# A change to a kernel

A Trainium2 kernel in raw Bass. Each change is traced through the code before it is run; then its result is given, and at the end why.

## The inputs

From the reference program:

~~~python
D_MODEL = 1024
BATCH = 1
SEQ = 512
DEPTH = 2
HEAD_DIM = 64
N_DIFF = 4
DIFF_V = 2 * HEAD_DIM
N_FOX = 8
N_SB = 8
N_BRANCH = 3
D_FF = 2816
Q_BLOCK = 128
EPS = 1e-6
SUBLN_EPS = 1e-5
A_QK = N_DIFF * 2 * HEAD_DIM
W_A = N_DIFF * DIFF_V
W_B = N_FOX * HEAD_DIM
W_C = N_SB * HEAD_DIM
IN_SIZES = (A_QK, A_QK, W_A, W_B, W_B, W_B, N_FOX, W_C, W_C, W_C, N_BRANCH * D_MODEL)
N_IN = 9 * 512 + N_FOX + N_BRANCH * D_MODEL
kernel_name = "hybrid_diff_fox_stickbreak_macaron"
_drawn_inputs = setup_inputs
def setup_inputs(seed: int = 0) -> dict:
    key = jax.random.key(seed)
    ks = jax.random.split(key, 24)
    f32 = jnp.float32
    def nrm(k, shape, fan_in):
        return jax.random.normal(k, shape, f32) * fan_in ** -0.5
    def gain(k, shape):
        return 1.0 + 0.05 * jax.random.normal(k, shape, f32)
    return {
        "x": jax.random.normal(ks[0], (BATCH, SEQ, D_MODEL), f32),
        "ffn1_norm": gain(ks[1], (DEPTH, D_MODEL)),
        "ffn1_w1": nrm(ks[2], (DEPTH, D_MODEL, D_FF), D_MODEL),
        "ffn1_w3": nrm(ks[3], (DEPTH, D_MODEL, D_FF), D_MODEL),
        "ffn1_w2": nrm(ks[4], (DEPTH, D_FF, D_MODEL), D_FF),
        "mix_norm": gain(ks[5], (DEPTH, D_MODEL)),
        "w_in": nrm(ks[6], (DEPTH, D_MODEL, N_IN), D_MODEL),
        "forget_bias": jax.random.uniform(ks[7], (DEPTH, N_FOX), f32, 1.0, 4.0),
        "diff_lq1": 0.1 * jax.random.normal(ks[8], (DEPTH, HEAD_DIM), f32),
        "diff_lk1": 0.1 * jax.random.normal(ks[9], (DEPTH, HEAD_DIM), f32),
        "diff_lq2": 0.1 * jax.random.normal(ks[10], (DEPTH, HEAD_DIM), f32),
        "diff_lk2": 0.1 * jax.random.normal(ks[11], (DEPTH, HEAD_DIM), f32),
        "diff_subln": gain(ks[12], (DEPTH, DIFF_V)),
        "proj_a": nrm(ks[13], (DEPTH, W_A, D_MODEL), W_A),
        "proj_b": nrm(ks[14], (DEPTH, W_B, D_MODEL), W_B),
        "proj_c": nrm(ks[15], (DEPTH, W_C, D_MODEL), W_C),
        "w_out": nrm(ks[16], (DEPTH, D_MODEL, D_MODEL), D_MODEL),
        "ffn2_norm": gain(ks[17], (DEPTH, D_MODEL)),
        "ffn2_w1": nrm(ks[18], (DEPTH, D_MODEL, D_FF), D_MODEL),
        "ffn2_w3": nrm(ks[19], (DEPTH, D_MODEL, D_FF), D_MODEL),
        "ffn2_w2": nrm(ks[20], (DEPTH, D_FF, D_MODEL), D_FF),
        "final_norm": gain(ks[21], (D_MODEL,)),
    }
def setup_inputs(seed=0):
    import zlib
    import numpy as np
    out = dict(_drawn_inputs(seed))
    spreads = {}
    factors = {'diff_lq1': 3.531, 'diff_lk2': 3.203}
    for name, (base, spread) in spreads.items():
        noise = np.random.default_rng([zlib.crc32(name.encode()), seed]).standard_normal(out[name].shape)
        drawn = base * np.exp(spread * noise) if base else spread * noise
        out[name] = __import__('jax').numpy.asarray(drawn.astype(out[name].dtype))
    for name, factor in factors.items():
        out[name] = (out[name] * factor).astype(out[name].dtype)
    return out
~~~

## The kernel

This version passes the check below. Parts that the changes do not touch are left out, as marked.

~~~python
from contextlib import ExitStack, contextmanager
import math
import numpy as np
import concourse.bass as bass
from concourse import mybir
F32 = mybir.dt.float32
F32R = mybir.dt.float32r
BF16 = mybir.dt.bfloat16
F16 = mybir.dt.float16
ACT = mybir.ActivationFunctionType
ALU = mybir.AluOpType
AX_X = mybir.AxisListType.X
P = 128
D_MODEL, SEQ, DEPTH, D_FF = 1024, 512, 2, 2816
HEAD = 64
N_DIFF, N_FOX, N_SB = 4, 8, 8
EPS, SUBLN_EPS = 1e-6, 1e-5
ND = D_MODEL // P
# ... lines 19 to 25 left out
UNIT = 8
SLOTS = 3
QK_TILES = 18
RAWS = SLOTS + 1
# ... lines 30 to 41 left out
PIECES = 7
# ... lines 43 to 49 left out
V_COLS = 3 * 2 * SEQ
GAINS = 3 * DEPTH + 1
P_GAIN = 0
P_SUBLN = P_GAIN + GAINS * ND
P_FB = P_SUBLN + DEPTH
P_WF = P_FB + DEPTH
P_END = P_WF + DEPTH * ND * N_FOX
C_IDENT, C_ONES, C_SEL = 0, P, 2 * P
# ... lines 58 to 64 stand in the diff
GROUPS = (LATE[:4], LATE[4:8])
PLAIN_DOWN = (0, 1, *range(2, NF - 2, 2), *LATE[8:-1], NF - 2, NF - 1)
# ... lines 67 to 70 left out
LANDINGS = tuple(1 + DEPTH * (2 * (UP_UNITS // RAWS + DOWN_UNITS // RAWS) + HEAD_UNITS * NT // SLOTS + TAIL_UNITS // SLOTS
# ... lines 72 to 81 left out
    def next(self, n=1):
        self.n += n
        return self.n
class Counts:
    def __init__(self, eng, sems):
        self.eng = eng
        self.reg, self.more, self.base = {}, {}, {}
        for s in sems:
            self.reg[s] = eng.alloc_register(f"count_{len(self.reg)}_{eng.engine}".replace(".", "_"))
            eng.reg_mov(self.reg[s], 0)
            self.more[s], self.base[s] = 0, 0
    def value(self, sem, ahead=0):
        if self.base[sem] is None:
            self.base[sem] = self.eng.snap(self.reg[sem])
        return self.base[sem] + (self.more[sem] + ahead)
    def skip(self, sem, n=1):
        self.more[sem] += n
    def next(self, sem, n=1):
        self.more[sem] += n
        return self.value(sem)
    def peek(self, sem, n=1):
        return self.value(sem, n)
    def fold(self):
        for s, n in self.more.items():
            if n:
                self.eng.reg_add(self.reg[s], self.reg[s], n)
            self.more[s] = 0
            self.base[s] = None
    def read(self):
        for s in self.reg:
            self.base[s] = None
    @contextmanager
    def turns(self, first, last):
        self.fold()
        with self.eng.Fori(first, last) as i:
            self.read()
            yield i
            self.fold()
        self.read()
def trunk(nc, x, stream, params, lambdas, const, const_r, const_b, out):
    ctx = ExitStack()
    with ctx:
        def sb(name, cols, dt=F32):
            return ctx.enter_context(nc.sbuf_tensor(name, [P, cols], dt))
# ... lines 126 to 130 left out
        QK = 2 * O_LO
        PT_HI = QK + QK_TILES * SEQ
        PT_LO = PT_HI + PT_SIZE
        AREA = PT_LO + PT_SIZE
# ... lines 135 to 140 left out
        w_hi = sb("w_hi", PIECES * SEQ, F32R)
        w_lo_whole, w_lo = sb_two("w_lo", PIECES * SEQ)
        rstd = sb("rstd", SEQ)
        area_whole, area = sb_two("area", AREA)
        v_area_whole, v_area = sb_two("v_area", V_COLS)
        o_rest = w_raw[:, SLOTS * UNIT * P:SLOTS * UNIT * P + SEQ]
        o_whole = w_raw[:, SLOTS * UNIT * P + SEQ:RAWS * UNIT * P]
        scratch, scratch_r = sb_two("scratch", 8 * SEQ)
        bias_l = w_lo_whole[:, (PIECES - 1) * SEQ:]
        base_l = sb("base_l", SEQ, F16)
# ... lines 151 to 156 stand in the diff
        stat = sb("stat", 24)
        ident, ones = (cst[:, c:c + P] for c in (C_IDENT, C_ONES))
        def g_hi(f):
            return area[:, f * 2 * SEQ:f * 2 * SEQ + SEQ]
        def g_lo(f):
            return area[:, f * 2 * SEQ + SEQ:(f + 1) * 2 * SEQ]
        def half(hd):
            return slice(hd * HEAD, (hd + 1) * HEAD)
# ... lines 165 to 172 left out
        def k_bias(branch, hd):
            return qk_tile(branch * 8 + 6 + hd)
        run_rounded = q_rest(0, 0)
# ... lines 176 to 180 left out
        def tile(k):
            return scratch[:, k * SEQ:(k + 1) * SEQ]
# ... lines 183 to 192 left out
        def token_sum(which, k, tail=False):
# ... lines 194 to 204 left out
        def whole(which, k, tail=False):
# ... lines 206 to 257 left out
        def piece_source(n, units, tail=False):
            if n == 2:
                return third_place(tail)
            which, part = ((0, 0), (1, 0), None, (0, 1), (0, 0), (0, 1), (1, 1))[n]
# ... lines 262 to 278 left out
            return tile((7, 2, 3)[k])
        def first_square(d):
# ... lines 281 to 286 stand in the diff
            return w[:, (k * UNIT + b) * P:(k * UNIT + b + 1) * P]
        def sem(name):
            return ctx.enter_context(nc.semaphore(name))
# ... lines 290 to 294 left out
        const_set = sem("const_set")
        zeros_set = sem("zeros_set")
        landed = [sem(f"landed{k}") for k in range(RAWS)]
        sum_set = sem("sum_set")
        snap_set = sem("snap_set")
        w_hi_set = sem("w_hi_set")
        w_set = sem("w_set")
        unit_done = sem("unit_done")
        vec_done = sem("vec_done")
        act_done = sem("act_done")
        pads_set = sem("pads_set")
# ... lines 306 to 311 stand in the diff
        rstd_set = sem("rstd_set")
        gate_in = sem("gate_in")
        gate_out = sem("gate_out")
        hid_set = sem("hid_set")
        g_hi_set = sem("g_hi_set")
        g_set = sem("g_set")
        g_part_set = sem("g_part_set")
        lam_in = sem("lam_in")
        lam_out = sem("lam_out")
# ... lines 321 to 326 stand in the diff
        qk_hi_set = sem("qk_hi_set")
        qk_set = sem("qk_set")
# ... lines 329 to 338 left out
        beta_set = sem("beta_set")
# ... lines 340 to 358 left out
        block = ctx.enter_context(nc.Block())
        @block.sync
        def _(sp):
# ... lines 362 to 456 left out
            for k in range(SLOTS):
                sp.wait_ge(landed[k], 16 * LANDINGS[k])
        @block.gpsimd
        def _(pool):
            pool.memset(area[:, 0:SEQ].bitcast(F32), 0.0).then_inc(warm_set, 1)
            pool.memset(masks[:, P:MASK_ZEROS + (NQ - 1) * P], 0.0).then_inc(zeros_set, 1)
            for layer in range(DEPTH):
                pool.wait_ge(forget_mm, layer + 1)
                pool.memset(q_rest(2, 0)[half(1), :].bitcast(F32), 0.0).then_inc(pads_set, 1)
                pool.wait_ge(pads_set, 4 * layer + 1)
                pool.memset(q_rest(2, 1)[half(0), :].bitcast(F32), 0.0).then_inc(pads_set, 1)
                for n, part in enumerate((PT_HI, PT_LO)):
                    pool.wait_ge(pads_set, 4 * layer + 2 + n)
                    zeros = area[:, part + PT_OFF[-1] - P:part + PT_OFF[-1]]
# ... lines 471 to 477 stand in the diff
                pe.matmul(dst, hi, x_hi, start=start, stop=False, **kw)
                pe.matmul(dst, hi, x_lo, start=False, stop=False, **kw)
                return pe.matmul(dst, lo, x_hi, start=False, stop=stop, **kw)
            def u(k):
                return u_hi[:, k * SEQ:(k + 1) * SEQ], u_lo[:, k * SEQ:(k + 1) * SEQ]
            def u_unit(bank, k, part=(0, UNIT), first=False):
                if part[0] == 0:
                    pe.wait_ge(w_set, c.next(w_set))
                for b in range(*part):
                    if first:
                        pe.wait_ge(u_set, c.next(u_set))
# ... lines 489 to 497 stand in the diff
                    at = (n if at_place is None else at_place) * SEQ + k * P
                    last = three(dst, w_hi[:, at:at + P], w_lo[:, at:at + P], *x(k), start=start and k == 0,
                                 stop=k == 3, skip_group_check=True)
                last.then_inc(unit_done, 1)
            def hidden_pair(s, first=False):
                pe.wait_ge(hid_set, c.next(hid_set, 2 if first else 1))
                pair(banks(s), first)
            def pair(of, first=False, tail=False):
                both, late, across = (half_bank(b) for b in of)
                product(0, both, lambda k: tokens(FIRST, k), True)
                if first:
                    pe.wait_ge(u_set, c.next(u_set, 4))
                product(1, across, lambda k: token_sum(ACROSS, k, tail), True)
                pe.wait_ge(snap_set, c.next(snap_set))
                if first:
                    pe.wait_ge(u_set, c.next(u_set, 4))
                product(2, both, lambda k: token_sum(TURNED, k, tail), False)
                product(3, late, lambda k: tokens(SECOND_LATE, k), True)
                pe.wait_ge(snap_set, c.next(snap_set, 2))
                if first:
                    pe.wait_ge(u_set, c.next(u_set, 8))
# ... lines 519 to 532 left out
            def down_pair(n):
                of = down_banks(n % 2)
                first, second = (ps[:, b, :] for b in of[:2])
# ... lines 536 to 539 left out
                else:
                    pe.wait_ge(h_set, c.peek(h_set, 0))
                    c.skip(h_set, 2)
                def pieces_set():
                    if n == 0:
                        pe.wait_ge(g_part_set, c.next(g_part_set, 4))
# ... lines 546 to 551 left out
                pe.wait_ge(snap_set, c.next(snap_set))
# ... lines 553 to 555 left out
                product(3, first[:, left], lambda k: hidden_half(1, k, 0), False, place(3))
                pe.wait_ge(snap_set, c.next(snap_set, 2))
                pieces_set()
                product(4, sums, lambda k: hidden_sum(SECOND, k), False, place(4))
                product(5, first[:, right], lambda k: hidden_half(1, k, 1), False, place(5))
                pieces_set()
# ... lines 562 to 573 stand in the diff
                    u_unit(2 * f + 1, (2 * f + 1) % SLOTS).then_inc(unit_done, 1)
                hidden_pair(0, first=True)
                with c.turns(0, (NF - PLAIN - 1) // 2) as _i:
                    hidden_pair(1)
                    hidden_pair(0)
                c.skip(hid_set, 2)
                pe.wait_ge(rstd_set, c.next(rstd_set))
                for n in range(ND // 2):
# ... lines 582 to 593 stand in the diff
                pe.wait_ge(rows_set, c.next(rows_set))
                if hd == 0:
# ... lines 596 to 598 left out
                for i in range(NQ):
                    n, m = max(WIDE, (i + 1) * P), slice(i * P, (i + 1) * P)
                    dst = ps[:, SB0 + i, 0:n]
# ... lines 602 to 642 left out
            def stick_scores(hd):
# ... lines 644 to 646 left out
                for i in range(NQ):
                    n, m = max(WIDE, (i + 1) * P), slice(i * P, (i + 1) * P)
                    dst = ps[:, SB0 + i, 0:n]
# ... lines 650 to 654 left out
            def unit(k, first_block=0, end=UNIT, first=False, before=True):
                if first_block == 0 and (k > 1 or k == 0 and before):
                    pe.wait_ge(staged, c.next(staged, 1 if k else 2))
                last = u_unit(k % 2, k % SLOTS, (first_block, end), first)
                if end == UNIT:
                    last.then_inc(unit_done, 1)
# ... lines 661 to 673 left out
            def heads(before):
                if before:
                    rest_of_tile(unit)
                    unit(2)
                    turn_probs(0)
                    unit(3, 0, 3)
                    weighted_whole()
                    unit(3, 3, 5)
# ... lines 682 to 696 stand in the diff
                unit(4, 3, 6)
                turn_values(0)
                turn_probs(0)
                unit(4, 6)
                unit(5, 0, 4)
                weighted(2, 0, before)
# ... lines 703 to 760 left out
            def tail():
# ... lines 762 to 782 left out
                for d in range(2):
                    pe.wait_ge(h_set, c.next(h_set))
                    pe.wait_ge(w_set, c.next(w_set))
                    out_blocks(d, range(UNIT - 1))
                for d in range(2):
                    out_blocks(d, (UNIT - 1,)).then_inc(unit_done, 1)
                for d in range(2, ND):
                    pe.wait_ge(h_set, c.next(h_set))
                    pe.wait_ge(w_set, c.next(w_set))
                    out_blocks(d, range(UNIT)).then_inc(unit_done, 1)
                c.skip(tail_read, 12 + 5 * (ND // 2 - 1))
# ... lines 794 to 810 stand in the diff
            return stat[:, 8 + 4 * buf + i:9 + 4 * buf + i]
        def inverse(buf, i):
# ... lines 813 to 819 stand in the diff
            return prob[buf][:, Q_OFF[i]:Q_OFF[i] + (i + 1) * P]
        def kept_after(i):
            return prob[1][:, Q_OFF[i] + 1:Q_OFF[i] + (i + 1) * P + (i > 0)]
        def half_tile(hd):
            return ps[:, AUX, :].rearrange("p (j e) -> p j e", j=NQ)[:, :, hd * HEAD:(hd + 1) * HEAD]
        def half_val(branch, hd, part):
            at = HEAD * (hd ^ part)
# ... lines 827 to 833 stand in the diff
                return act.activation(dst, src, ACT.Copy)
            def split(k, after=1, raw=None, blocks=UNIT):
                raw = k if raw is None else raw
                if after:
                    act.wait_ge(unit_done, c.next(unit_done, after))
                act.wait_ge(landed[raw], c.next(landed[raw], 16))
                hi(w_hi[:, k * UNIT * P:(k * UNIT + blocks) * P], w_raw[:, raw * UNIT * P:(raw * UNIT + blocks) * P]
                   ).then_inc(w_hi_set, 1)
            def u_part(at, gain):
                act.activation(u_hi[:, bass.ds(at, SEQ)], h[:, bass.ds(at, SEQ)], ACT.Copy, scale=times(gain)
                               ).then_inc(u_hi_set, 1)
            def follow(at, gain):
# ... lines 846 to 851 stand in the diff
                act.activation(rstd[:], ps[:, 7, :], ACT.Ln, bias=cst[:, C_EPS:C_EPS + 1],
                               scale=1.0 / D_MODEL).then_inc(act_done, 1)
                act.wait_ge(act_done, c.next(act_done))
                act.activation(rstd[:], rstd[:], ACT.Exp, scale=-0.5).then_inc(rstd_set, 1)
            def silu(t):
                act.wait_ge(gate_in, c.next(gate_in))
                act.activation(t, t, ACT.Silu).then_inc(gate_out, 1)
            def hidden_hi(at):
                act.wait_ge(hid_set, c.next(hid_set))
                hi(area[:, bass.ds(at, SEQ)], area_whole[:, bass.ds(at + SEQ, SEQ)]).then_inc(g_hi_set, 1)
            def scaled(k, gain, tail=False):
                act.activation(whole(SCALED, k, tail), h_half(k, 1), ACT.Copy, scale=times(gain)).then_inc(u_hi_set, 1)
            def across_hi(k, tail=False):
                act.wait_ge(sum_set, c.next(sum_set))
                hi(token_sum(ACROSS, k, tail)[0], whole(DIFF, k, tail)).then_inc(u_hi_set, 1)
            def turned_sum_hi(k, tail=False):
                act.wait_ge(sum_set, c.next(sum_set, 1 if k else 5))
                hi(token_sum(TURNED, k, tail)[0], whole(OWN, k, tail)).then_inc(u_hi_set, 1)
            def all_sum_hi(k, tail=False):
                act.wait_ge(sum_set, c.next(sum_set))
                hi(token_sum(ALL, k, tail)[0], whole(LAST, k, tail)).then_inc(u_hi_set, 1)
# ... lines 873 to 937 left out
            def down_hi(n, at, gain):
# ... lines 939 to 969 left out
                act.wait_ge(unit_done, c.next(unit_done, 2))
# ... lines 971 to 973 left out
                follow(at, gain)
# ... lines 975 to 986 stand in the diff
                across_hi(3)
# ... lines 988 to 1025 left out
                c.fold()
                for n in range(ND // 2):
# ... lines 1028 to 1054 stand in the diff
                    src = tile(k % 2)[half(hd), :]
                    if which == 0:
                        hi(q_twice(branch, hd)[half(1 - hd), :], src)
                        last = hi(q_twice(branch, hd)[half(hd), :], src)
                    else:
                        last = hi(k_both(branch, hd)[half(hd), :], src)
                        if branch != 2:
                            last = hi(k_bias(branch, hd)[half(hd), :], src)
                last.then_inc(qk_hi_set, 1)
# ... lines 1064 to 1069 left out
            def turned_hi(j):
                if j == 0:
                    act.wait_ge(probs_turned, c.next(probs_turned))
                hi(keys(PT_HI, j), ps[:, SB0 + j, 0:(NQ - j) * P]).then_inc(pt_hi_set, 1)
# ... lines 1074 to 1123 left out
            def heads(t, before):
                if before:
# ... lines 1126 to 1131 left out
                    qk_hi(2, 2, 1)
                    output_square()
                    split(2)
# ... lines 1135 to 1151 stand in the diff
                turned_hi(0)
                turned_hi(1)
# ... lines 1154 to 1156 left out
                qk_hi(1, 0, 3, 2)
# ... lines 1158 to 1332 left out
            act.wait_ge(landed[0], c.next(landed[0], 16))
            hi(w_hi[:, 0:SEQ], w_raw[:, 0:SEQ]).then_inc(w_hi_set, 1)
            u_part(SEQ, P_GAIN + 1)
            hi(w_hi[:, SEQ:2 * SEQ], w_raw[:, SEQ:2 * SEQ]).then_inc(w_hi_set, 1)
# ... lines 1337 to 1341 left out
            act.activation(acc, h[:, 0:SEQ], ACT.Square).then_inc(acc_set, 1)
            for d in range(1, ND):
                if d >= 5:
                    act.wait_ge(acc_set, d - 3)
                act.activation(first_square(d), h[:, d * SEQ:(d + 1) * SEQ], ACT.Square).then_inc(sq_set, 1)
                if d == 4:
                    split(2, after=0)
            act.wait_ge(small_landed, 16 * 2)
            act.wait_ge(zeros_set, 1)
# ... lines 1351 to 1366 stand in the diff
            scored = Steps()
            def lo(dst, src, hi_part):
                return dve.tensor_tensor(dst, src, hi_part.bitcast(F32), ALU.subtract)
            def split(k, raw=None, blocks=UNIT):
                dve.wait_ge(w_hi_set, c.next(w_hi_set))
                at = slice(k * UNIT * P, (k * UNIT + blocks) * P)
                raw = k if raw is None else raw
                lo(w_lo[:, at], w_raw[:, raw * UNIT * P:(raw * UNIT + blocks) * P], w_hi[:, at]).then_inc(w_set, 1)
                c.skip(w_set)
            def u_part(at, gain):
                dve.wait_ge(u_hi_set, c.next(u_hi_set))
                dve.scalar_tensor_tensor(u_lo[:, bass.ds(at, SEQ)], h[:, bass.ds(at, SEQ)], times(gain),
                                         u_hi[:, bass.ds(at, SEQ)].bitcast(F32), ALU.mult, ALU.subtract
                                         ).then_inc(u_set, 1)
            def add_square(square):
# ... lines 1382 to 1387 stand in the diff
                dve.wait_ge(h_set, c.next(h_set))
                add_square(SQ)
                u_part(at, gain)
            def halved(at, bank):
                dve.tensor_tensor(tile(4), ps[:, bank, :], rstd[:], ALU.mult).then_inc(vec_done, 1)
                dve.wait_ge(vec_done, c.next(vec_done))
                dve.scalar_tensor_tensor(h[:, bass.ds(at, SEQ)], tile(4), 0.5, h[:, bass.ds(at, SEQ)],
                                         ALU.mult, ALU.add).then_inc(h_set, 1)
            def square():
                dve.wait_ge(h_set, c.next(h_set))
                add_square(SQ)
            def plain_gate(f):
                dve.wait_ge(unit_done, c.next(unit_done))
                dve.tensor_tensor(plain_tile(f), ps[:, 2 * f, :], rstd[:], ALU.mult).then_inc(gate_in, 1)
            def plain_up(f):
                dve.wait_ge(unit_done, c.next(unit_done))
                dve.wait_ge(gate_out, c.next(gate_out))
                at = f * (2 * SEQ) + SEQ
                dve.tensor_tensor(area_whole[:, at:at + SEQ], plain_tile(f), ps[:, 2 * f + 1, :], ALU.mult
                                  ).then_inc(hid_set, 1)
# ... lines 1408 to 1524 left out
            def hidden_sum_lo(which, k):
                hi_part, lo_part = hidden_sum(which, k)
# ... lines 1527 to 1553 left out
            def hidden_parts(which):
                dve.wait_ge(sum_set, c.value(sum_set))
                for k in range(4):
                    if which == FIRST:
                        hi_half, lo_half = hidden_half(0, k, 0)
                        lo(lo_half, hidden_whole(0, k, 0), hi_half).then_inc(g_part_set, 1)
                    else:
                        f = GROUPS[1][k]
                        at = f * 2 * SEQ + SEQ
                        lo(g_lo(f), area_whole[:, at:at + SEQ], g_hi(f)).then_inc(g_part_set, 1)
            def add_products(s, right, at):
                values = (gate_tile(s), tile(2 * s + 1))[right]
                dve.wait_ge(snap_set, c.next(snap_set, 1 if right else 3))
                if right:
                    dve.tensor_tensor(up_half(s, 1), up_half(s, 1), up_half(s, 0), ALU.add).then_inc(vec_done, 1)
                else:
                    dve.tensor_tensor(gate_half(s, 1), gate_half(s, 1), up_half(s, 1), ALU.add).then_inc(vec_done, 1)
                dve.wait_ge(vec_done, c.next(vec_done))
                dve.tensor_tensor(values, values, rstd[:], ALU.mult).then_inc(vec_done, 1)
                dve.wait_ge(vec_done, c.next(vec_done))
# ... lines 1574 to 1580 stand in the diff
                    piece_lo(m, units, DOWN, place(m))
                if n:
# ... lines 1583 to 1616 left out
                dve.wait_ge(unit_done, c.next(unit_done, 3 + PIECES))
                halved(at, down_banks(s)[0])
                if last:
                    square()
                    last_products(n, at + SEQ)
# ... lines 1622 to 1629 stand in the diff
                    u_part(at, gain)
                    split(2, 2 - 2 * s)
# ... lines 1632 to 1638 stand in the diff
                across(2, own + 2)
                across(3, own + 3)
                second(0, own + 4)
# ... lines 1642 to 1647 stand in the diff
                turned_sum(3, own + 3)
                split(0, raw=3)
# ... lines 1650 to 1661 left out
                dve.wait_ge(rstd_set, c.next(rstd_set))
# ... lines 1663 to 1691 left out
                pair_vec(0, PLAIN * (2 * SEQ), first=True)
# ... lines 1693 to 1695 left out
                    pair_vec(0, at + 2 * SEQ)
                pair_vec(1, (NF - 2) * (2 * SEQ))
# ... lines 1698 to 1738 stand in the diff
            def take(k, scale):
                if k >= 2:
                    dve.wait_ge(qk_set, c.peek(qk_set, 0))
                dve.wait_ge(unit_done, c.next(unit_done))
                dve.scalar_tensor_tensor(tile(k % 2), ps[:, k % 2, :], scale, rstd[:], ALU.mult, ALU.mult
                                         ).then_inc(staged, 1)
# ... lines 1745 to 1747 left out
            def qk_lo(branch, which, k):
                dve.wait_ge(qk_hi_set, c.next(qk_hi_set))
                for hd in range(2):
                    src = tile(k % 2)[half(hd), :]
                    if which == 0:
                        last = lo(q_rest(branch, hd)[half(hd), :], src, q_twice(branch, hd)[half(hd), :])
                    else:
                        last = lo(k_both(branch, hd)[half(1 - hd), :], src, k_both(branch, hd)[half(hd), :])
                last.then_inc(qk_set, 1)
                c.skip(qk_set)
# ... lines 1758 to 1854 left out
            def heads(t, layer, before):
                if before:
                    rest_of_tile(t, layer, take)
                    turned_lo(0)
                    turned_lo(1)
# ... lines 1860 to 1868 stand in the diff
                stick_runs(2)
                stick_weights(1)
                stick_runs(3)
                stick_weights(2)
# ... lines 1873 to 1878 stand in the diff
                turned_lo(0)
# ... lines 1880 to 1882 left out
                take(4, 1.0)
# ... lines 1884 to 1944 left out
            def plain_mix(n, bank, d, before, done=None):
                m, part = tile(4), tile(5)
# ... lines 1947 to 2015 left out
            def products_vec(p, mixed):
                d, last = 2 * p, p == ND // 2 - 1
                units = tail_raws(p + 1, 0)
                first, second = turn_banks(5 * p - 2), turn_banks(5 * p - 1)
# ... lines 2020 to 2052 left out
            def pair_mix(bank, gates, done, n=0, mixes=None):
                m, part = tile(6), tile(7)
# ... lines 2055 to 2151 left out
            for layer in range(DEPTH):
# ... lines 2153 to 2155 left out
                dve.tensor_scalar(lam[:, layer:layer + 1], lam[:, layer:layer + 1], -lam_init(layer), None,
                                  ALU.add).then_inc(vec_done, 1)
                dve.wait_ge(vec_done, c.next(vec_done))
                dve.tensor_scalar(lam[:, 2 + layer:3 + layer], par[:, P_SUBLN + layer:P_SUBLN + layer + 1],
                                  1.0 - lam_init(layer), None, ALU.mult).then_inc(vec_done, 1)
# ... lines 2161 to 2163 left out
            dve.wait_ge(w_hi_set, c.next(w_hi_set))
            lo(w_lo[:, 0:SEQ], w_raw[:, 0:SEQ], w_hi[:, 0:SEQ]).then_inc(w_set, 1)
            c.skip(w_set)
            u_part(SEQ, P_GAIN + 1)
            dve.wait_ge(w_hi_set, c.next(w_hi_set))
            lo(w_lo[:, SEQ:2 * SEQ], w_raw[:, SEQ:2 * SEQ], w_hi[:, SEQ:2 * SEQ])
            for k in range(1, 4):
                dve.wait_ge(x_landed[k], 16 * 2 if k == 3 else 16)
                u_part(2 * k * SEQ, P_GAIN + 2 * k)
                u_part((2 * k + 1) * SEQ, P_GAIN + 2 * k + 1)
            split(1)
            dve.wait_ge(acc_set, c.next(acc_set))
            for d in range(1, ND):
                add_square(first_square(d))
# ... lines 2178 to 2184 stand in the diff
            for d in range(ND):
                g = P_GAIN + 3 * DEPTH * ND + d
                dve.scalar_tensor_tensor(tile(d), h[:, d * SEQ:(d + 1) * SEQ], par[:, g:g + 1], rstd[:],
                                         ALU.mult, ALU.mult).then_inc(y_set, 1)
def constants():
# ... lines 2190 to 2197 left out
    for head in range(N_DIFF):
        c[:, C_SEL + N_FOX + head] = ((row == ALIBI_L) | (row == ALIBI_R)) * 2.0 ** (-8.0 * (head + 1) / N_DIFF)
    for g, sign in enumerate((-1, -1, 1, 1)):
        c[:, C_MASK + g] = sign * (group == g)
    c[:, C_EPS], c[:, C_EPS + 1] = EPS, SUBLN_EPS
    r = np.zeros((P, ROUNDED * P), np.float32)
    def block(n):
# ... lines 2205 to 2210 stand in the diff
    left[(group == 2) | (group == 3)] = 1
    right[group < 2] = 1
# ... lines 2213 to 2215 left out
def weight_stream(a):
    empty = np.zeros((1, P, UNIT, P), np.float32)
    branch = {"a": 0, "b": 3 * 512, "c": 9 * 512 + N_FOX - 3 * 512}
    gate0 = 9 * 512 + N_FOX
    def columns(w, at, n=1):
        return w[:, at:at + n * P].reshape(ND, P, n, P).transpose(2, 1, 0, 3)
    def ffn(w1, w3, w2):
        both = np.stack([columns(w1, 0, NF), columns(w3, 0, NF)], 1).reshape(2 * NF, P, UNIT, P)
        blocks = w2.reshape(NF, P, ND, P).transpose(2, 1, 0, 3)
        plain, seven = blocks[:, :, list(PLAIN_DOWN)], blocks[:, :, [*GROUPS[0], *GROUPS[1]]]
        down = []
        for d in range(0, ND, 2):
            both_plain = np.concatenate([plain[d], plain[d + 1], np.zeros((P, UNIT - 4, P), np.float32)], 1)
            units = both_plain.reshape(P, 4, UNIT, P).transpose(1, 0, 2, 3)
            down += [units[:2], seven[d:d + 2], units[2:]]
        down = np.concatenate(down, 0)
        return [both, down]
# ... lines 2233 to 2285 left out
~~~

## The check

Each version is built for the chip and then run in the instruction-level simulator with its race detector on. The run must end, and the outputs must be finite and agree with the reference within bounds. A version can fail by a data race, a semaphore race, a deadlock, NaN or inf, wrong values, a read of memory that it has not written, or a refusal by the build. The simulator fills memory that was never written with NaN and refuses most reads of bytes that still belong to an earlier tile.

## Change 1, to the kernel above

~~~diff
--- before.py
+++ after.py
@@ -58,7 +58,7 @@
 C_MASK = C_SEL + N_FOX + N_DIFF
 C_EPS = C_MASK + 4
 C_END = C_EPS + 2
-R_CAUSAL, R_BEFORE, ROUNDED = 0, 1, 2
+R_CAUSAL, R_BEFORE, R_ONES, ROUNDED = 0, 1, 2, 3
 MASK_ZEROS = P + 2
 TAIL_ORDER = (1, 2, 0)
 LATE = tuple(range(PLAIN, NF, 2))
@@ -151,6 +151,7 @@
         base_r = sb("base_r", SEQ, F16)
         cst = sb("cst", C_END)
         masks = sb("masks", MASK_ZEROS + NQ * P, BF16)
+        ones_r = sb("ones_r", P, F32R)
         before_b, causal_w = masks[:, 0:NQ * P], masks[:, MASK_ZEROS:]
         par = sb("par", P_END)
         lam = sb("lam", 16)
@@ -281,6 +282,8 @@
             return (tile(4), tile(6), bias_l, rstd[:])[d % 4]
         prob = [scratch[:, 2 * SEQ:2 * SEQ + TRI], scratch[:, 2 * SEQ + TRI:2 * SEQ + 2 * TRI]]
         acc = tile(7)
+        acc_hi, acc_lo = (w[:, (PIECES - 1) * SEQ:PIECES * SEQ] for w in (w_hi, w_lo))
+        forget_rest, key_sums = (v_area_whole[:, k * SEQ:(k + 1) * SEQ] for k in range(2))
         ps = ctx.enter_context(nc.psum_tensor("ps", [P, 8, SEQ], F32))
         AUX, OB, SB0 = 2, 3, 4
         def slot(w, k, b=0):
@@ -306,6 +309,8 @@
         h_set = sem("h_set")
         sq_set = sem("sq_set")
         acc_set = sem("acc_set")
+        acc_hi_set = sem("acc_hi_set")
+        acc_lo_set = sem("acc_lo_set")
         u_hi_set = sem("u_hi_set")
         u_set = sem("u_set")
         ms_set = sem("ms_set")
@@ -321,6 +326,7 @@
         wf_hi_set = sem("wf_hi_set")
         wf_set = sem("wf_set")
         forget_mm = sem("forget_mm")
+        forget_turned = sem("forget_turned")
         forget_in = sem("forget_in")
         forget_out = sem("forget_out")
         staged = sem("staged")
@@ -471,7 +477,7 @@
                     pool.memset(zeros.bitcast(F32), 0.0).then_inc(pads_set, 1)
         @block.tensor
         def _(pe):
-            c = Counts(pe, [g_part_set, snap_set, w_set, u_set, acc_set, rstd_set, hid_set, g_set, h_set, wf_set, staged,
+            c = Counts(pe, [acc_lo_set, g_part_set, snap_set, w_set, u_set, acc_set, rstd_set, hid_set, g_set, h_set, wf_set, staged,
                             rows_set, qk_set, v_set, exp_set, prob_set, pt_set, o_sq, o_rstd, o_norm,
                             o_whole_set, o_set, tail_read, m_set, pads_set])
             def three(dst, hi, lo, x_hi, x_lo, start, stop, **kw):
@@ -489,9 +495,14 @@
                     last = three(ps[:, bank, :], slot(w_hi, k, b), slot(w_lo, k, b), *u(b),
                                  start=b == 0, stop=b == UNIT - 1)
                 return last
-            def sum_of_squares():
+            def whole_sum_of_squares():
                 pe.wait_ge(acc_set, c.next(acc_set, ND))
                 pe.matmul(ps[:, 7, :], ones, acc, start=True, stop=True).then_inc(ms_set, 1)
+            def sum_of_squares():
+                c.skip(acc_set, ND)
+                pe.wait_ge(acc_lo_set, c.next(acc_lo_set))
+                pe.matmul(ps[:, 7, :], ones_r[:], acc_hi, start=True, stop=False)
+                pe.matmul(ps[:, 7, :], ones_r[:], acc_lo, start=False, stop=True).then_inc(ms_set, 1)
             def product(n, dst, x, start, at_place=None):
                 pe.wait_ge(w_set, c.next(w_set))
                 for k in range(4):
@@ -562,12 +573,15 @@
                 product(6, second[:, left], lambda k: hidden_sum(LAST, k), False, place(6))
                 pe.wait_ge(snap_set, c.next(snap_set))
                 plain_down(LAST_SLOT, of, False)
-            def ffn(order):
+            def ffn(order, first=False):
                 c.skip(w_set, order.index(0))
                 u_unit(0, 0, first=True).then_inc(unit_done, 1)
                 c.skip(w_set, order.index(1) - order.index(0) - 1)
                 u_unit(1, 1).then_inc(unit_done, 1)
-                sum_of_squares()
+                if first:
+                    whole_sum_of_squares()
+                else:
+                    sum_of_squares()
                 c.skip(w_set, 1 - order.index(1))
                 for f in range(1, PLAIN):
                     u_unit(2 * f, 2 * f % SLOTS).then_inc(unit_done, 1)
@@ -582,12 +596,12 @@
                     down_pair(n)
                 c.skip(g_set, N_PLAIN)
             def forget():
-                pe.wait_ge(const_set, 1)
                 pe.wait_ge(wf_set, c.next(wf_set))
                 for k in range(ND):
                     at = PT_HI + k * P
-                    last = three(ps[:, AUX, :], area[:, at:at + P], area[:, at + ND * P:at + ND * P + P], *u(k),
-                                 start=k == 0, stop=k == ND - 1)
+                    u_k_hi, u_k_lo = u(k)
+                    pe.matmul(ps[:, AUX, :], area[:, at:at + P], u_k_hi, start=k == 0, stop=False)
+                    last = pe.matmul(ps[:, AUX, :], area[:, at:at + P], u_k_lo, start=False, stop=k == ND - 1)
                 last.then_inc(forget_mm, 1)
                 pe.wait_ge(rstd_set, c.next(rstd_set))
             def scores(branch, hd):
@@ -682,15 +696,15 @@
                     diff_norm()
                 else:
                     unit(0, first=True, before=False)
+                    pe.wait_ge(const_set, 1)
                     sum_of_squares()
-                    unit(1, 0, 2)
+                    unit(1, 0, 3)
                     forget()
-                    unit(1, 2)
+                    unit(1, 3)
                     unit(2)
-                    unit(3, 0, 5)
                     pe.wait_ge(pads_set, c.next(pads_set, 4))
                 stick_scores(0)
-                unit(3, 5)
+                unit(3, 5 if before else 0)
                 unit(4, 0, 3)
                 if before:
                     pe.wait_ge(o_rstd, c.next(o_rstd))
@@ -794,17 +808,17 @@
             pe.wait_ge(warm_set, 1)
             for _n in range(IDLE_PRODUCTS):
                 pe.matmul(ps[:, 7, :], area[:, 0:P], area[:, 0:SEQ], start=True, stop=True)
-            for _l in range(DEPTH):
-                ffn((0, 1, 2))
+            for layer in range(DEPTH):
+                ffn((0, 1, 2), layer == 0)
                 mixer()
                 ffn((2, 0, 1))
             for _n in range(LAST_PRODUCTS):
                 pe.matmul(ps[:, 0, :], area[:, 0:P], area[:, 0:SEQ], start=True, stop=True)
-            sum_of_squares()
+            whole_sum_of_squares()
         SQ = tile(5)
         def times(gain):
             return par[:, bass.ds(gain, 1)]
-        wf_bank = area[:, PT_HI:PT_HI + 2 * ND * P]
+        wf_bank = area[:, PT_HI:PT_HI + ND * P]
         def neg_max(buf, i):
             return stat[:, 4 * buf + i:4 * buf + i + 1]
         def total(buf, i):
@@ -813,7 +827,10 @@
             return stat[:, 16 + 4 * buf + i:17 + 4 * buf + i]
         def wf_source(layer, k):
             at = P_WF + layer * (ND * N_FOX) + k * N_FOX
-            return par[:, bass.ds(at, N_FOX)].unsqueeze(1).broadcast_to([P, P // N_FOX, N_FOX])
+            return par[:, bass.ds(at, N_FOX)].unsqueeze(1).broadcast_to([P, HEAD // N_FOX, N_FOX])
+        def wf_part(k, part):
+            at = k * P + part * HEAD
+            return wf_bank[:, at:at + HEAD].rearrange("p (r n) -> p r n", n=N_FOX)
         def keys(part, j):
             return area[:, part + PT_OFF[j]:part + PT_OFF[j] + (NQ - j) * P]
         def query_block(buf, i):
@@ -827,7 +844,7 @@
             return val(branch, hd).rearrange("p (j e) -> p j e", j=NQ)[:, :, at:at + HEAD]
         @block.scalar
         def _(act):
-            c = Counts(act, [sum_set, *landed, unit_done, act_done, h_set, ms_set, gate_in, hid_set, forget_in,
+            c = Counts(act, [acc_set, sum_set, *landed, unit_done, act_done, h_set, ms_set, gate_in, hid_set, forget_in,
                              staged, turned, score_set, max_set, probs_turned, o_mm, o_ms,
                              o_whole_set, o_norm, tail_read, m_mid])
             def hi(dst, src):
@@ -846,6 +863,9 @@
                 act.wait_ge(h_set, c.next(h_set))
                 act.activation(SQ, h[:, bass.ds(at, SEQ)], ACT.Square).then_inc(sq_set, 1)
                 u_part(at, gain)
+            def squares_hi():
+                act.wait_ge(acc_set, c.next(acc_set, ND))
+                hi(acc_hi, acc).then_inc(acc_hi_set, 1)
             def norm():
                 act.preload_act_table_set(LN_EXP)
                 act.wait_ge(ms_set, c.next(ms_set))
@@ -975,12 +995,16 @@
                 if last:
                     c.skip(unit_done)
                     follow(at + SEQ, gain + 1)
-            def ffn(gain):
+            def ffn(gain, first=False):
                 own = gain - ND
                 scaled(0, own)
                 scaled(1, own + 1)
                 scaled(2, own + 2)
                 scaled(3, own + 3)
+                if first:
+                    c.skip(acc_set, ND)
+                else:
+                    squares_hi()
                 across_hi(0)
                 across_hi(1)
                 across_hi(2)
@@ -1028,27 +1052,31 @@
                     down_hi(n, 2 * n * SEQ, gain + 2 * n)
                 c.fold()
             def forget(layer):
+                squares_hi()
                 for k in range(ND):
-                    dst = wf_bank[:, k * P:(k + 1) * P].rearrange("p (r n) -> p r n", n=N_FOX)
-                    last = hi(dst, wf_source(layer, k))
+                    last = hi(wf_part(k, 0), wf_source(layer, k))
                 last.then_inc(wf_hi_set, 1)
                 norm()
                 split(0)
                 qk_hi(2, 0, 0)
+                act.wait_ge(forget_mm, layer + 1)
+                for hd in range(2):
+                    last = act.activation(tile(4)[half(hd), :], ps[half(1 - hd), AUX, :], ACT.Copy)
+                last.then_inc(forget_turned, 1)
                 act.wait_ge(forget_in, c.next(forget_in))
                 act.activation(tile(2), tile(3), ACT.Abs).then_inc(act_done, 1)
                 act.wait_ge(act_done, c.next(act_done))
                 act.activation(tile(2), tile(2), ACT.Exp, scale=-1.0).then_inc(act_done, 1)
                 act.wait_ge(act_done, c.next(act_done))
                 act.activation(tile(2), tile(2), ACT.Ln, bias=1.0).then_inc(forget_out, 1)
+                qk_hi(2, 2, 1)
                 act.wait_ge(forget_in, c.next(forget_in))
                 hi(run_rounded, tile(4)).then_inc(forget_out, 1)
             def key_bias():
                 act.wait_ge(forget_in, c.next(forget_in))
                 for branch in (1, 0):
                     for hd in range(2):
-                        last = hi(k_bias(branch, hd)[half(1 - hd), :], tile(6)[half(1 - hd), :])
-                last.then_inc(act_done, 1)
+                        hi(k_bias(branch, hd)[half(1 - hd), :], key_sums[half(1 - hd), :])
             def qk_hi(branch, which, k, takes=1):
                 act.wait_ge(staged, c.next(staged, takes))
                 for hd in range(2):
@@ -1135,17 +1163,18 @@
                     output_rstd()
                 else:
                     split(1)
-                    qk_hi(2, 2, 1)
-                    key_bias()
-                    split(2)
                 act.preload_act_table(ACT.Sigmoid)
                 if not before:
-                    act.wait_ge(act_done, c.next(act_done))
+                    act.wait_ge(forget_in, c.next(forget_in))
                 stick_sigmoids(0)
                 stick_sigmoids(1)
                 stick_sigmoids(2)
                 stick_sigmoids(3)
+                if not before:
+                    split(2)
                 split(0)
+                if not before:
+                    key_bias()
                 values_hi(2)
                 if before:
                     output_hi(0, t - 1)
@@ -1351,16 +1380,17 @@
             hi(causal_w[:, (NQ - 1) * P:], scratch[:, R_CAUSAL * P:(R_CAUSAL + 1) * P])
             hi(before_b[:, 0:P], scratch[:, R_BEFORE * P:(R_BEFORE + 1) * P])
             hi(before_b[:, P:P + 1], ident[:, 0:1])
+            hi(ones_r[:], scratch[:, R_ONES * P:(R_ONES + 1) * P])
             hi(base_l[:], scratch[:, 1024:1024 + SEQ])
             hi(base_r[:], scratch[:, 1024 + SEQ:1024 + 2 * SEQ]).then_inc(const_set, 1)
             for layer in range(DEPTH):
-                ffn(layer * (3 * ND) + (P_GAIN + ND))
+                ffn(layer * (3 * ND) + (P_GAIN + ND), first=layer == 0)
                 mixer(layer, layer * (3 * ND) + (P_GAIN + 2 * ND))
                 ffn(layer * (3 * ND) + (P_GAIN + 3 * ND))
             norm()
         @block.vector
         def _(dve):
-            c = Counts(dve, [w_hi_set, w_set, sum_set, snap_set, unit_done, vec_done, h_set, sq_set, acc_set, u_hi_set,
+            c = Counts(dve, [acc_hi_set, w_hi_set, w_set, sum_set, snap_set, unit_done, vec_done, h_set, sq_set, acc_set, u_hi_set,
                              rstd_set, gate_out, g_hi_set, qk_hi_set,
                              v_hi_set, exp_set, keep_set, beta_set, run_set, pt_hi_set, o_rstd, o_norm, o_rest_set, o_hi_set,
                              proj_mm, tail_read, prob_set, qk_set])
@@ -1382,6 +1412,9 @@
                 dve.wait_ge(sq_set, c.next(sq_set))
                 dve.tensor_tensor(acc, acc, square, ALU.add).then_inc(acc_set, 1)
                 dve.wait_ge(acc_set, c.next(acc_set))
+            def squares_lo():
+                dve.wait_ge(acc_hi_set, c.next(acc_hi_set))
+                lo(acc_lo, acc, acc_hi).then_inc(acc_lo_set, 1)
             def update(at, bank, factor, gain):
                 dve.scalar_tensor_tensor(h[:, bass.ds(at, SEQ)], ps[:, bank, :], factor,
                                          h[:, bass.ds(at, SEQ)], ALU.mult, ALU.add).then_inc(h_set, 1)
@@ -1574,7 +1607,7 @@
                 dve.scalar_tensor_tensor(h[:, bass.ds(at, SEQ)], values, 0.5, h[:, bass.ds(at, SEQ)],
                                          ALU.mult, ALU.add).then_inc(vec_done, 1)
                 c.skip(vec_done)
-            def down_vec(n, at, gain):
+            def down_vec(n, at, gain, to_mixer):
                 s, last = n % 2, n == ND // 2 - 1
                 units = raws(1 - s)
                 def down_piece(m):
@@ -1622,8 +1655,11 @@
                     u_part(at, gain)
                     square()
                     u_part(at + SEQ, gain + 1)
+                    if to_mixer:
+                        squares_lo()
                     split(1)
-                    split(2)
+                    if not to_mixer:
+                        split(2)
                 else:
                     split(1, 3 - 2 * s)
                     square()
@@ -1632,7 +1668,7 @@
             def last_products(n, at):
                 dve.wait_ge(unit_done, c.next(unit_done))
                 halved(at, down_banks(n % 2)[1])
-            def ffn(gain):
+            def ffn(gain, first=False, to_mixer=False):
                 own = gain - ND
                 across(0, own)
                 across(1, own + 1)
@@ -1642,6 +1678,8 @@
                 second(1, own + 5)
                 second(2, own + 6)
                 second(3, own + 7)
+                if not first:
+                    squares_lo()
                 turned_sum(0, own)
                 turned_sum(1, own + 1)
                 turned_sum(2, own + 2)
@@ -1698,41 +1736,46 @@
                 last_pair_vec(0, (NF - 1) * (2 * SEQ))
                 with c.turns(0, 1) as i:
                     for n in range(ND // 2):
-                        down_vec(n, 2 * n * SEQ, gain + (i + 2 * n))
+                        down_vec(n, 2 * n * SEQ, gain + (i + 2 * n), to_mixer)
             def forget(layer):
                 dve.wait_ge(wf_hi_set, layer + 1)
                 for k in range(ND):
-                    dst, hi_part = (wf_bank[:, (n + k) * P:(n + k + 1) * P].rearrange("p (r n) -> p r n", n=N_FOX)
-                                    for n in (ND, 0))
-                    last = lo(dst, wf_source(layer, k), hi_part)
+                    last = lo(wf_part(k, 1), wf_source(layer, k), wf_part(k, 0))
                 last.then_inc(wf_set, 1)
+                split(2)
                 dve.wait_ge(rstd_set, c.next(rstd_set))
                 stage_qk(2, 0, 0)
                 y, soft, neg, run = tile(3), tile(2), tile(6), tile(4)
                 dve.wait_ge(forget_mm, layer + 1)
-                dve.tensor_tensor(y, ps[:, AUX, :], rstd[:], ALU.mult).then_inc(vec_done, 1)
+                dve.wait_ge(forget_turned, layer + 1)
+                dve.tensor_tensor(y, ps[:, AUX, :], run, ALU.add).then_inc(vec_done, 1)
+                dve.wait_ge(vec_done, c.next(vec_done))
+                dve.tensor_tensor(y, y, rstd[:], ALU.mult).then_inc(vec_done, 1)
                 dve.wait_ge(vec_done, c.next(vec_done))
                 dve.tensor_scalar(y, y, par[:, bass.ds(layer + P_FB, 1)], None, ALU.add).then_inc(forget_in, 1)
-                dve.wait_ge(forget_in, layer * 3 + 1)
+                dve.wait_ge(forget_in, layer * 4 + 1)
                 dve.tensor_scalar(neg, y, -1.0, 0.0, ALU.mult, ALU.max).then_inc(vec_done, 1)
                 dve.wait_ge(vec_done, c.next(vec_done))
+                take(1, 1.0)
                 dve.wait_ge(forget_out, layer * 2 + 1)
                 dve.tensor_tensor_scan(run, soft, neg, 0.0, ALU.add, ALU.add).then_inc(forget_in, 1)
-                dve.wait_ge(forget_in, layer * 3 + 2)
+                qk_lo(2, 2, 1)
+                dve.wait_ge(forget_in, layer * 4 + 2)
                 dve.wait_ge(forget_out, layer * 2 + 2)
+                lo(forget_rest, run, run_rounded).then_inc(forget_in, 1)
+                split(1)
+            def mask(k):
+                return cst[:, C_MASK + k:C_MASK + k + 1]
+            def sums_of_forget(layer):
                 run_hi = run_rounded.bitcast(F32)
-                lo(soft, run, run_rounded).then_inc(vec_done, 1)
+                dve.wait_ge(forget_in, layer * 4 + 3)
+                dve.scalar_tensor_tensor(bias_l, run_hi, mask(0), base_l[:], ALU.mult, ALU.add).then_inc(vec_done, 1)
+                dve.scalar_tensor_tensor(key_sums, run_hi, mask(2), base_r[:], ALU.mult, ALU.add).then_inc(vec_done, 1)
                 dve.wait_ge(vec_done, c.next(vec_done))
-                def mask(k):
-                    return cst[:, C_MASK + k:C_MASK + k + 1]
-                dve.scalar_tensor_tensor(bias_l, run_hi, mask(0), base_l[:], ALU.mult, ALU.add).then_inc(vec_done, 1)
+                dve.scalar_tensor_tensor(bias_l, forget_rest, mask(1), bias_l, ALU.mult, ALU.add).then_inc(vec_done, 1)
                 dve.wait_ge(vec_done, c.next(vec_done))
-                dve.scalar_tensor_tensor(bias_l, soft, mask(1), bias_l, ALU.mult, ALU.add).then_inc(vec_done, 1)
+                dve.scalar_tensor_tensor(key_sums, forget_rest, mask(3), key_sums, ALU.mult, ALU.add).then_inc(forget_in, 1)
                 dve.wait_ge(vec_done, c.next(vec_done))
-                stage(1, 1.0)
-                dve.scalar_tensor_tensor(neg, run_hi, mask(2), base_r[:], ALU.mult, ALU.add).then_inc(vec_done, 1)
-                dve.wait_ge(vec_done, c.next(vec_done))
-                dve.scalar_tensor_tensor(neg, soft, mask(3), neg, ALU.mult, ALU.add).then_inc(forget_in, 1)
             def stage(k, scale):
                 take(k, scale)
                 split(k % SLOTS)
@@ -1860,9 +1903,10 @@
                     turned_lo(2)
                     turned_lo(3)
                     qk_lo(2, 0, 0)
-                qk_lo(2, 2, 1)
+                    qk_lo(2, 2, 1)
                 take(2, 1.0)
-                split(2)
+                if before:
+                    split(2)
                 stick_runs(0)
                 stick_runs(1)
                 stick_weights(0)
@@ -1873,6 +1917,9 @@
                 stick_weights(3)
                 if before:
                     output_lo(0, t - 1, layer)
+                else:
+                    sums_of_forget(layer)
+                    split(2)
                 take(3, SCALE)
                 values_lo(2)
                 split(0)
@@ -2178,7 +2225,7 @@
                 if d == 4:
                     split(2)
             for layer in range(DEPTH):
-                ffn(layer * (3 * ND) + (P_GAIN + ND))
+                ffn(layer * (3 * ND) + (P_GAIN + ND), first=layer == 0, to_mixer=True)
                 mixer(layer, layer * (3 * ND) + (P_GAIN + 2 * ND))
                 ffn(layer * (3 * ND) + (P_GAIN + 3 * ND))
             dve.wait_ge(rstd_set, c.next(rstd_set))
@@ -2205,6 +2252,7 @@
         return r[:, n * P:(n + 1) * P]
     block(R_CAUSAL)[:] = np.where(q > k, NEG, 0)
     block(R_BEFORE)[:] = (q == k - 1)[:, ::-1]
+    block(R_ONES)[:] = 1
     pos = np.arange(SEQ)
     b = np.zeros((P, 2 * SEQ), np.float32)
     left, right = b[:, :SEQ], b[:, SEQ:]
~~~

### Trace

1. Hunks in order.
- Constants: `ROUNDED` 2 to 3; new `ones_r` [128,128] F32R.
- `acc_hi`, `acc_lo` are columns 3072:3584 of `w_hi`, `w_lo`; `forget_rest`, `key_sums` are columns 0:512 and 512:1024 of `v_area_whole`.
- New semaphores `acc_hi_set`, `acc_lo_set`, `forget_turned`.
- PE: split sum of squares except in the first and final norms; `forget` takes two matmuls per block; the `const_set` wait moves earlier; units 1 and 3 are cut differently.
- `wf_bank` shrinks to 1024 columns, high and low halves side by side.
- ACT: `squares_hi`, the swapped copy out of bank `AUX`, earlier `qk_hi(2, 2, 1)`, later `split(2)` and `key_bias`.
- DVE: `squares_lo`, reordered splits, `sums_of_forget` separate, `forget_in` four per layer.
- Host: `block(R_ONES)[:] = 1`.

2. `ones_r`: does its writer precede its reader? `hi(ones_r[:], scratch[:, 256:384])` stands before the `base_r` copy that does `.then_inc(const_set, 1)` on the same in-order ACT queue. PE's first use is mixer 0, after `pe.wait_ge(const_set, 1)`; ffn 0 takes `whole_sum_of_squares`. The source block ends at column 384, below the base data at 1024. The load is in left-out lines. `ones_r` adds 512 bytes per partition; the total cannot be formed because `O_LO` and `PT_SIZE` are not printed.

3. Counts of the split norm. Non-first sums are mixer 0, ffn2 0, ffn1 1, mixer 1, ffn2 1: five on PE. ACT runs `squares_hi` in both `forget` calls and three `ffn` calls with `first` false: five. DVE runs `squares_lo` twice through `to_mixer` and three times in `ffn`: five. On `acc_set`, ACT skips 8 for ffn 0 and then waits 16, 24, and so on; PE skips 8 per split sum, so its final wait is 8 + 5·8 + 8 = 56, which is seven norms of eight. `acc_set` joins ACT's list, `acc_hi_set` DVE's, `acc_lo_set` PE's. The counts agree.

4. Can `squares_lo` deadlock inside the last `down_vec`? DVE has already run `square()` and both `u_part` calls, so `acc_set` is at the next multiple of 8. ACT's `follow(at + SEQ, gain + 1)` precedes `forget`, whose first line is `squares_hi()`. Nothing in it needs DVE's later `split(1)`. In `ffn`, `squares_hi` follows four `scaled` calls and likewise needs only finished squares. PE's `u_unit(0)` and `u_unit(1)` do not hold DVE before `squares_lo`. No printed cycle appears.

5. Who else owns columns 3072:3584? Unit slots 0 to 2 end at 3·1024 = 3072. Piece 6, `bias_l` and the four blocks of `LAST_SLOT` share the bytes. Where a feed-forward precedes the norm, the last product on these bytes comes no later than the `unit_done` that the last `halved` awaits, hence precedes the final `acc_set`; where the mixer does, it comes before the `unit_done` that the last `update` follows; ACT waits for that `acc_set` before writing `acc_hi`, and DVE waits for `acc_hi_set`. In the mixer, `bias_l` is written after DVE's `rstd_set` wait, and `rstd` follows `ms_set`, PE's read of `acc_lo`. For the next ffn, DVE's `dve.wait_ge(rstd_set, c.next(rstd_set))` stands before `pair_vec`; the exact ACT piece order is left out.

6. `forget` arithmetic. Each 128-column block holds 64 high columns, 8 repeats of 8 heads, then 64 low ones. `broadcast_to([P, HEAD // N_FOX, N_FOX])` and the rearrange both give [128,8,8]. After `u_hi` and `u_lo`, output partitions 0:64 hold high·u and 64:128 low·u. ACT copies each half to the opposite half of `tile(4)`; DVE's `ps[:, AUX, :]` plus `run` gives the full sum on all 128 partitions. One PSUM input is legal for VectorE. Groups of 8 repeat evenly over 64, so head alignment is kept.

7. Bank 2: do ACT and DVE meet there? The Trainium skill's PSUM page says even two reads by different engines on one bank and quadrant collide. DVE has `dve.wait_ge(forget_turned, layer + 1)`, incremented by the second copy; both precede it in FIFO. PE goes on with banks 1 and 0, then `SB0` upward, so its matmuls are elsewhere at that moment.

8. `tile(4)` is written by ACT after `forget_mm`. Its last DVE user, `halved`, finished before the squares. DVE reads it in the add, and the scan overwrites it only after `forget_in` and `forget_out`.

9. `forget_in` per layer: bias, scan, `forget_rest`, `key_sums` make four. DVE waits 4·layer+1, +2, +3. ACT waits once before Abs, once before rounding, once before the sigmoids, once in `key_bias`: four.

10. Removed `act_done` wait: it kept sigmoids from overwriting `tile(6)` before `key_bias` read it. `prob` occupies tiles 2 to 6 (if `TRI` is 1280). Key sums are now in `v_area`. DVE's last read of `tile(4)` is the `forget_rest` subtraction, the third `forget_in`, which ACT awaits before `stick_sigmoids(0)`. The scan's reads of tiles 2 and 6 come earlier.

11. `forget_rest` and `key_sums` against values: DVE writes after `forget_mm`, when the preceding feed-forward is over. ACT's `values_hi(2)` comes after `key_bias`, which waited for the fourth `forget_in`; so even an overlapping value tile is written after DVE's last read. `key_bias` has no increment, but later ACT increments, such as `qk_hi(1, 0, 3, 2)`, follow it in strict FIFO.

12. `sums_of_forget`: `vec_done` rises 1, 2, the first wait covers `bias_l`, the second covers `key_sums`, the third covers the second `bias_l`. `run_rounded` is q_rest(0, 0); its branch 0 overwrite belongs to later `qk_lo` work and to `rows`, in lines left out.

13. Order of splits. ACT: 0, 1, 2, 0. DVE: 0 in `stage_qk`, 1 at the end of `forget`, 2 after the sums, 0 after `take(3)`. The earlier `split(2)` precedes DVE's rstd wait and serves `unit(2)`. PE's units 3, 4, 5, 6 take them in that order.

14. Cycle at the new places? DVE `take(1)` needs unit 1, which PE finishes after rstd alone. ACT `qk_hi(2, 2, 1)` needs `take(1)`, and DVE issues it before waiting for `forget_out`. DVE's `qk_lo(2, 2, 1)` follows the scan. Then PE's `stick_scores(0)` can run, then sigmoids, weights and sums. ACT's `split(0)` needs unit 3, whose staged wait is met by `take(1)`. DVE `split(2)` needs ACT's, issued before `key_bias`. The chain advances.

15. Weighing: no printed line fails. The riskiest new access is the shared `w_lo` tail used as `acc_lo` and then `bias_l`, closed by the rstd wait behind `ms_set`; the untotalled 512 bytes and unseen piece order leave a small doubt. The forecast is a pass.

Verdict before the run: it passes the check (chance of passing: 82 in 100).

### Result

The version passed the check. It also gave the right result on a Trainium2 chip.

## Why change 1 passed

A near version failed with a data race:

~~~text
RaceCondition: Single-core race (core 0)
WRITE(scratch_whole) without proper synchronization with prior op READ(scratch_whole) which is DVE instruction #587, but this WRITE is only synchronized with DVE instructions through #586.
Prior Instruction I-24997 : DVE TensorTensor wait:S[forget_out]>=2 out=[dt.float32@v_area_whole_set:[[3072, 128], [1, 512]]] in=[dt.float32@scratch_whole_set+2048:[[4096, 128], [1, 512]], dt.float32@area_set+14336:[[24320, 128], [1, 512]]] op=AluOpType.subtract  update:S[vec_done]++1
[cut]
~~~

From that version to this one:

~~~diff
--- before.py
+++ after.py
@@ -1165,4 +1165,6 @@
                     split(1)
                 act.preload_act_table(ACT.Sigmoid)
+                if not before:
+                    act.wait_ge(forget_in, c.next(forget_in))
                 stick_sigmoids(0)
                 stick_sigmoids(1)
@@ -1752,5 +1754,5 @@
                 dve.wait_ge(vec_done, c.next(vec_done))
                 dve.tensor_scalar(y, y, par[:, bass.ds(layer + P_FB, 1)], None, ALU.add).then_inc(forget_in, 1)
-                dve.wait_ge(forget_in, layer * 3 + 1)
+                dve.wait_ge(forget_in, layer * 4 + 1)
                 dve.tensor_scalar(neg, y, -1.0, 0.0, ALU.mult, ALU.max).then_inc(vec_done, 1)
                 dve.wait_ge(vec_done, c.next(vec_done))
@@ -1759,14 +1761,13 @@
                 dve.tensor_tensor_scan(run, soft, neg, 0.0, ALU.add, ALU.add).then_inc(forget_in, 1)
                 qk_lo(2, 2, 1)
-                dve.wait_ge(forget_in, layer * 3 + 2)
+                dve.wait_ge(forget_in, layer * 4 + 2)
                 dve.wait_ge(forget_out, layer * 2 + 2)
-                lo(forget_rest, run, run_rounded).then_inc(vec_done, 1)
-                c.skip(vec_done)
+                lo(forget_rest, run, run_rounded).then_inc(forget_in, 1)
                 split(1)
             def mask(k):
                 return cst[:, C_MASK + k:C_MASK + k + 1]
-            def sums_of_forget():
+            def sums_of_forget(layer):
                 run_hi = run_rounded.bitcast(F32)
-                dve.wait_ge(vec_done, c.value(vec_done))
+                dve.wait_ge(forget_in, layer * 4 + 3)
                 dve.scalar_tensor_tensor(bias_l, run_hi, mask(0), base_l[:], ALU.mult, ALU.add).then_inc(vec_done, 1)
                 dve.scalar_tensor_tensor(key_sums, run_hi, mask(2), base_r[:], ALU.mult, ALU.add).then_inc(vec_done, 1)
@@ -1918,5 +1919,5 @@
                     output_lo(0, t - 1, layer)
                 else:
-                    sums_of_forget()
+                    sums_of_forget(layer)
                     split(2)
                 take(3, SCALE)
~~~

The place most likely to break is `tile(4)`. DVE's `lo(forget_rest, run, run_rounded)` reads it as `run`, while ACT's `stick_sigmoids`, by step 10 of the trace (their body is left out), write `prob`, which starts at `2 * SEQ` in the same `scratch` and spans tiles 2 to 6 if `TRI` is 1280.

The near version's message names the read: the subtract with input `scratch_whole_set+2048`, which is column 4·512, `tile(4)`, and output `v_area_whole_set`. It then incremented `vec_done`, a semaphore absent from ACT's `Counts` list. ACT's second `forget_in` wait covered only the scan, which precedes the subtract. The overwriting instruction is cut from the message; it is likely a sigmoid. DVE #586, the last one the write was ordered after, is likely the end of `qk_lo(2, 2, 1)`, since scores depend on it.

The passing version moves that increment to `.then_inc(forget_in, 1)` and adds `act.wait_ge(forget_in, c.next(forget_in))` before `stick_sigmoids(0)`. That makes four increments a layer, so the DVE waits become `layer * 4 + 1`, `+ 2` and `+ 3`. No cycle arises there: the subtract waits for ACT's rounding copy, the second `forget_out`, which ACT issues in `forget`, before the new wait.

The deciding rule, that a write must be ordered after the earlier read, comes from the message. The Trainium skill's big-picture page agrees: engines run in parallel and synchronize only through semaphores.

The trace in hindsight. The forecast was right. Step 10 decided it, identifying the subtraction as DVE's last read of `tile(4)` and the new ACT wait as the line that covers it; step 9's count of four increments holds.

Step 14 is false in "which PE finishes after rstd alone": PE's `forget`, ahead of `unit(1, 3)`, also waits on `wf_set`. DVE increments `wf_set` before its own `rstd_set` wait, so no cycle follows.

Step 15 ranked the `w_lo` tail as riskiest; the near run shows the tighter spot was `tile(4)`.

The pass settles the space for `ones_r` and the unseen piece order of step 5. Steps 2, 5, 10, 12 and 13 rested partly on left-out lines: the load of the constants, ACT's pieces, the body of `stick_sigmoids`, later `qk_lo` work, the body of `stage_qk`.

To carry over. When a reordering lets one engine reuse scratch earlier, find the other engine's last read of those bytes and check that the writer waits, directly or through a chain of waits, on an increment of this read, of a later compute instruction of the reading engine, or of an explicit drain of that engine or anything it issues behind the drain, then recount every wait on that semaphore.
